# A change to a kernel

A Trainium2 kernel in Tile. Each change is traced through the code before it is run; then its result is given, and at the end why.

## The inputs

From the reference program:

~~~python
D_MODEL = 2048
BATCH = 1
SEQ = 256
DEPTH = 2
HEAD_DIM = 128
MIX_WIDTH = D_MODEL
A_HEADS = 4
A_NOPE = 128
A_ROPE = 64
A_V = 128
Q_LORA_RANK = 448
KV_LORA_RANK = 512
B_HEADS = 6
B_KV_HEADS = 2
B_GROUP = B_HEADS // B_KV_HEADS
GRID_W = 64
C_HEADS = 6
C_BRANCHES = ((128, 1), (512, 4), (2048, 16))
D_FF = 4 * D_MODEL
ROPE_THETA = 10000.0
Q_BLOCK = 128
EPS = 1e-6
NEG_INF = -1e30
IN_SIZES = (Q_LORA_RANK, KV_LORA_RANK, A_ROPE,
            B_HEADS * HEAD_DIM, B_KV_HEADS * HEAD_DIM, B_KV_HEADS * HEAD_DIM,
            C_HEADS * HEAD_DIM, C_HEADS * HEAD_DIM, C_HEADS * HEAD_DIM)
IN_WIDTH = sum(IN_SIZES)
OUT_SIZES = (A_HEADS * A_V, B_HEADS * HEAD_DIM, C_HEADS * HEAD_DIM)
kernel_name = "hymba_style_mla_gqa2d_dilated_encoder"
_drawn_inputs = setup_inputs
def setup_inputs(seed: int = 0) -> dict:
    key = jax.random.key(seed)
    ks = jax.random.split(key, 16)
    f32 = jnp.float32
    def nrm(k, shape, scale):
        return jax.random.normal(k, shape, f32) * scale
    def gain(k, shape):
        return 1.0 + 0.02 * jax.random.normal(k, shape, f32)
    return {
        "x": jax.random.normal(ks[0], (BATCH, SEQ, D_MODEL), f32),
        "ln1_g": gain(ks[1], (DEPTH, D_MODEL)),
        "w_in": nrm(ks[2], (DEPTH, D_MODEL, IN_WIDTH), D_MODEL ** -0.5),
        "g_q_a": gain(ks[3], (DEPTH, Q_LORA_RANK)),
        "w_uq": nrm(ks[4], (DEPTH, Q_LORA_RANK, A_HEADS * (A_NOPE + A_ROPE)), Q_LORA_RANK ** -0.5),
        "g_kv_a": gain(ks[5], (DEPTH, KV_LORA_RANK)),
        "w_ukv": nrm(ks[6], (DEPTH, KV_LORA_RANK, A_HEADS * (A_NOPE + A_V)), KV_LORA_RANK ** -0.5),
        "g_qn_b": gain(ks[7], (DEPTH, HEAD_DIM)),
        "g_kn_b": gain(ks[8], (DEPTH, HEAD_DIM)),
        "g_out": gain(ks[9], (DEPTH, MIX_WIDTH)),
        "w_out": nrm(ks[10], (DEPTH, MIX_WIDTH, D_MODEL), MIX_WIDTH ** -0.5),
        "ln2_g": gain(ks[11], (DEPTH, D_MODEL)),
        "w_ff1": nrm(ks[12], (DEPTH, D_MODEL, D_FF), D_MODEL ** -0.5),
        "w_ff2": nrm(ks[13], (DEPTH, D_FF, D_MODEL), D_FF ** -0.5),
        "ln_f_g": gain(ks[14], (D_MODEL,)),
    }
def setup_inputs(seed=0):
    import zlib
    import numpy as np
    out = dict(_drawn_inputs(seed))
    spreads = {}
    factors = {'g_q_a': 8.0,
     'g_kv_a': 4.593,
     'g_qn_b': 6.376,
     'g_kn_b': 6.73,
     'g_out': 2.99,
     'ln2_g': 3.117,
     'ln_f_g': 2.822}
    for name, (base, spread) in spreads.items():
        noise = np.random.default_rng([zlib.crc32(name.encode()), seed]).standard_normal(out[name].shape)
        drawn = base * np.exp(spread * noise) if base else spread * noise
        out[name] = __import__('jax').numpy.asarray(drawn.astype(out[name].dtype))
    for name, factor in factors.items():
        out[name] = (out[name] * factor).astype(out[name].dtype)
    return out
~~~

## The kernel

This version passes the check below.

~~~python
import math
from collections import defaultdict
from contextlib import ExitStack
import concourse.bass as bass
import concourse.tile as tile
from concourse import mybir
from concourse.masks import make_identity
from concourse._compat import with_exitstack
F32 = mybir.dt.float32
F32R = mybir.dt.float32r
AF = mybir.ActivationFunctionType
ALU = mybir.AluOpType
AX = mybir.AxisListType
PSUM = bass.MemoryType.PSUM
P = 128
T = 256
D = 2048
KT = 16
DEPTH = 2
EPS = 1e-6
NG = 58
HL_BUFS = 5
RAW_BUFS = 3
WARM = 12
def split_chunks(u, n):
    if u == 0:
        return [512, 512, 1024]
    return [n] if n <= 1024 else [n // 2, n // 2]
GROUP = {"s": 0, "a": 0, "b": 0, "u": 1, "v": 0, "c": 0, "o": 2, "p": 2, "w": 2, "f": 3, "g": 4}
NGROUP = 5
def layer_units():
    names = [f"s{c}" for c in range(4)] + [f"a{m}" for m in range(4, 8)]
    names += ["b0", "b1", "un", "b2", "b3", "ur", "b4", "b5", "uk", "b6", "b7", "uv"]
    names += [f"v{k}" for k in range(8)]
    names += [f"c{m}" for m in range(12)]
    names += [f"o{m}" for m in range(8)]
    names += [f"p{m}" for m in range(8, 16)]
    names += [f"w{j}" for j in range(4)]
    for q in range(4):
        names += [f"f{16 * q + m}" for m in range(16)]
        names += [f"g{16 * q + m}" for m in range(16)]
    cols = {"ur": 1024, "o": 1280, "w": 1536}
    return [(n, cols.get(n, cols.get(n[0], 2048))) for n in names]
UNITS = layer_units()
POS = {n: i for i, (n, _) in enumerate(UNITS)}
X2_ORDER = list(range(8, 16)) + list(range(8))
@with_exitstack
def kernel_body(
    ctx: ExitStack,
    tc: tile.TileContext,
    xin: bass.AP,
    ws: list,
    gains: bass.AP,
    tabs: bass.AP,
    out: bass.AP,
):
    nc = tc.nc
    pe, act, dve, pool, sp = nc.tensor, nc.scalar, nc.vector, nc.gpsimd, nc.sync
    ctx.enter_context(tc.manual_schedule())
    const = ctx.enter_context(tc.tile_pool(name="const", bufs=1))
    sb = ctx.enter_context(tc.tile_pool(name="sb", bufs=1))
    ps = ctx.enter_context(tc.tile_pool(name="ps", bufs=1, space=PSUM))
    uid = [0]
    def nm(s):
        uid[0] += 1
        return f"{s}_{uid[0]}"
    def ring(dt=F32):
        return sb.tile([P, 512], dt, tag="ring", name=nm("ring"), bufs=26)
    def hxt():
        return sb.tile([P, 512], F32R, tag="hx", name=nm("hx"), bufs=16)
    def t1k():
        return sb.tile([P, T], F32, tag="t", name=nm("t"), bufs=6)
    def z2():
        return sb.tile([P, 512], F32, tag="z2", name=nm("z2"), bufs=4)
    def stat(n):
        return sb.tile([P, n], F32, tag=f"st{n}", name=nm("st"), bufs=8)
    def accbank():
        return ps.tile([P, 512], F32, tag="acc", name=nm("acc"), bufs=4)
    def attbank():
        return ps.tile([P, 512], F32, tag="att", name=nm("att"), bufs=3)
    units = [(l,) + u for l in range(DEPTH) for u in UNITS]
    chunks = []
    unit_chunks = []
    off = defaultdict(int)
    unit_src = []
    for u, (l, name, n) in enumerate(units):
        ids = []
        g = l * NGROUP + GROUP[name[0]]
        unit_src.append((g, off[g], n))
        off[g] += P * n
        o = 0
        for c in split_chunks(u, n):
            ids.append(len(chunks))
            chunks.append((u, o, c))
            o += c
        unit_chunks.append(ids)
    raw_t, hi_t, lo_t = {}, {}, {}
    loaded = [0]
    splitted = [0]
    def load_part(u, c0, c1):
        g, o, n = unit_src[u]
        if c0 == 0:
            raw_t[u] = sb.tile([P, 2048], F32, tag="raw", name=nm("raw"), bufs=RAW_BUFS)
        src = ws[g][o:o + P * n].rearrange("(p n) -> p n", n=n)
        sp.dma_start(out=raw_t[u][:, c0:c1], in_=src[:, c0:c1])
    def load_to(u):
        while loaded[0] < min(u, len(units)):
            load_part(loaded[0], 0, unit_src[loaded[0]][2])
            loaded[0] += 1
    def split_to(c):
        while splitted[0] < min(c, len(chunks)):
            k = splitted[0]
            u, o, n = chunks[k]
            load_to(u + 1)
            t = raw_t[u][:, o:o + n]
            hi = sb.tile([P, 1024], F32R, tag="hi", name=nm("hi"), bufs=HL_BUFS)
            lo = sb.tile([P, 1024], F32R, tag="lo", name=nm("lo"), bufs=HL_BUFS)
            act.activation(out=hi[:, :n], in_=t, func=AF.Copy)
            dve.tensor_tensor(out=lo[:, :n], in0=t, in1=hi[:, :n].bitcast(F32), op=ALU.subtract)
            hi_t[k], lo_t[k] = hi, lo
            splitted[0] += 1
            if k == unit_chunks[u][-1]:
                load_to(u + 1 + RAW_BUFS)
    ones = const.tile([P, P], F32, name="ones")
    pool.memset(ones, 1.0)
    small = ps.tile([P, 512], F32, name="small")
    for _ in range(WARM):
        pe.matmul(small[:, :P], ones, ones, start=True, stop=True)
    g_sb = const.tile([P, 2 * NG + 16], F32, name="g_sb")
    act.dma_start(out=g_sb, in_=gains)
    warm = const.tile([P, 1], F32, name="warm")
    act.activation(out=warm, in_=ones[:, 0:1], func=AF.Exp)
    xt = [const.tile([P, 2 * T], F32, name=f"xt{g}") for g in range(8)]
    parts = [(0, 0, 512), (0, 512, 1024), (0, 1024, 2048), (1, 0, 1024), (1, 1024, 2048), (2, 0, 1024),
             (2, 1024, 2048)]
    for g in range(8):
        sp.dma_start(out=xt[g], in_=xin[g])
        if g == 0:
            load_part(*parts.pop(0))
        if parts:
            load_part(*parts.pop(0))
    loaded[0] = RAW_BUFS
    ones_r = const.tile([P, P], F32R, name="ones_r")
    pool.tensor_copy(out=ones_r, in_=ones)
    ident = const.tile([P, P], F32, name="ident")
    make_identity(nc, ident)
    nhalf = const.tile([P, 16], F32, name="nhalf")
    pool.memset(nhalf, -0.5)
    def xs(m):
        return xt[m // 2][:, (m % 2) * T:(m % 2 + 1) * T]
    def gcol(l, base, k):
        c = l * NG + base + k
        return g_sb[:, c:c + 1]
    G_LN1, G_LN2, G_OUT, G_QA, G_KVA, G_QN, G_KN = 0, 16, 32, 48, 52, 56, 57
    def scaled_split(dst, src, g):
        act.activation(out=dst[:, :T], in_=src, func=AF.Copy, scale=g)
        dve.scalar_tensor_tensor(out=dst[:, T:], in0=src, scalar=g, in1=dst[:, :T].bitcast(F32),
                                 op0=ALU.mult, op1=ALU.subtract)
    def new_acc():
        return sb.tile([P, T], F32, tag="sacc", name=nm("sacc"), bufs=3)
    def add_sq(acc, src, first, n=P):
        if first:
            pool.tensor_tensor(out=acc[:n], in0=src, in1=src, op=ALU.mult)
            return
        s = sb.tile([P, 512], F32, tag="sq", name=nm("sq"), bufs=2)
        pool.tensor_tensor(out=s[:n, :T], in0=src, in1=src, op=ALU.mult)
        pool.tensor_tensor(out=acc[:n], in0=acc[:n], in1=s[:n, :T], op=ALU.add)
    nsum = [0]
    def sums_tile():
        nsum[0] += 1
        c = 16 * (nsum[0] % 8)
        return small[:, c:c + 16]
    def token_sums(b, col, src):
        for tb in range(2):
            pe.matmul(b[:, col + tb:col + tb + 1], src[:, tb * P:(tb + 1) * P], ones[:, 0:1],
                      start=True, stop=True)
    def rsqrt_mean(sums, n, w):
        ms = stat(w)
        r = stat(w)
        dve.tensor_scalar(out=ms, in0=sums, scalar1=1.0 / n, scalar2=EPS, op0=ALU.mult, op1=ALU.add)
        pool.tensor_tensor(out=r, in0=ms, in1=nhalf[:, :w], op=ALU.pow)
        return r
    def bcast_diag(r):
        d = sb.tile([P, 512], F32R, tag="sq", name=nm("diag"), bufs=2)
        for i in range(2):
            dve.tensor_scalar(out=d[:, i * P:(i + 1) * P], in0=ident, scalar1=r[:, i:i + 1], scalar2=None,
                              op0=ALU.mult)
        for i in range(2):
            dve.scalar_tensor_tensor(out=d[:, T + i * P:T + (i + 1) * P], in0=ident, scalar=r[:, i:i + 1],
                                     in1=d[:, i * P:(i + 1) * P].bitcast(F32), op0=ALU.mult, op1=ALU.subtract)
        return d
    def bcast_mm(d, b=None):
        if b is None:
            b = small[:, T:]
        pe.matmul(b, ones_r, d[:, :T], start=True, stop=False)
        pe.matmul(b, ones_r, d[:, T:], start=False, stop=True)
        return b
    def bcast_copy(b):
        t = rb_tile()
        act.activation(out=t, in_=b, func=AF.Copy)
        return t
    def rb_tile():
        return sb.tile([P, T], F32, tag="rb", name=nm("rb"), bufs=2)
    def zevac(acc, dst):
        t = t1k()
        act.activation(out=t, in_=acc[:, T:], func=AF.Copy)
        dve.tensor_tensor(out=dst, in0=acc[:, :T], in1=t, op=ALU.add)
    def resid3(acc, m):
        t = t1k()
        act.activation(out=t, in_=acc[:, T:], func=AF.Copy)
        dve.tensor_tensor(out=xs(m), in0=acc[:, :T], in1=xs(m), op=ALU.add)
        pool.tensor_tensor(out=xs(m), in0=xs(m), in1=t, op=ALU.add)
    def resid(acc, m):
        dve.tensor_tensor(out=xs(m), in0=acc[:, :T], in1=xs(m), op=ALU.add)
        dve.tensor_tensor(out=xs(m), in0=acc[:, T:], in1=xs(m), op=ALU.add)
    sched = defaultdict(list)
    nslots = len(units)
    per_layer = nslots // DEPTH
    slot_pe = {}
    slot_ev = {}
    def wtile(i, t, w=P):
        o = t * w
        for c in unit_chunks[i]:
            n = chunks[c][2]
            if o < n:
                return hi_t[c][:, o:o + w], lo_t[c][:, o:o + w]
            o -= n
    def mm_tile(i, t0, srcs, acc):
        n = len(srcs)
        for k in range(n):
            h, lo = wtile(i, t0 + k)
            s = srcs[k]
            pe.matmul(acc, h, s, start=k == 0, stop=False)
            pe.matmul(acc[:, T:], lo, s[:, :T], start=False, stop=k == n - 1)
    def layer(l):
        base = l * per_layer
        st = layer_state[l]
        def at(name, pos, f, d=0):
            i = POS[name] if isinstance(name, str) else name
            sched[base + i + d, pos].append(f)
        def define(name, f, e):
            slot_pe[base + POS[name]], slot_ev[base + POS[name]] = f, e
        hx = st["hx"]
        def load_tables():
            st["ta"] = ring()
            act.dma_start(out=st["ta"], in_=tabs[0])
            st["tb"] = ring()
            act.dma_start(out=st["tb"], in_=tabs[1])
        def gain_tables():
            for k, gi in (("tbq", G_QN), ("tbk", G_KN)):
                t = ring()
                dve.tensor_scalar(out=t, in0=st["tb"], scalar1=gcol(l, gi, 0), scalar2=None, op0=ALU.mult)
                st[k] = t
        def rope32(z, tab):
            zc = z.rearrange("p (a t) -> p a t", t=T)
            t2 = z2()
            c = tab[:, 0:T].unsqueeze(1).to_broadcast([P, 2, T])
            s_ = tab[:, T:2 * T].unsqueeze(1).to_broadcast([P, 2, T])
            v2 = t2.rearrange("p (a t) -> p a t", t=T)
            for eng, d, s in ((dve, 96, 64), (pool, 0, 32), (pool, 32, 0), (pool, 64, 96)):
                eng.tensor_tensor(out=v2[d:d + 32], in0=zc[s:s + 32], in1=s_[s:s + 32], op=ALU.mult)
            pool.tensor_tensor(out=zc, in0=zc, in1=c, op=ALU.mult)
            return z, t2
        def rope_add(t1, t2):
            dve.tensor_tensor(out=t1, in0=t1, in1=t2, op=ALU.add)
            return t1
        def split_tile(z, eng):
            hi, lo = ring(F32R), ring(F32R)
            act.activation(out=hi, in_=z, func=AF.Copy)
            eng.tensor_tensor(out=lo, in0=z, in1=hi.bitcast(F32), op=ALU.subtract)
            return hi, lo
        def gemm_acc(name, t0, srcs, acc=None):
            if acc is None:
                acc = accbank()
            mm_tile(base + POS[name], t0, srcs, acc)
            return acc
        at("s1", "post", load_tables)
        at("s3", "post", gain_tables)
        def a_ev(m, acc):
            st["z", m] = t1k()
            zevac(acc, st["z", m])
        def a_hi(m):
            z = st["z", m]
            d = ring(F32R)
            st.setdefault("cq" if m < 4 else "ckv", []).append(d)
            g = gcol(l, G_QA, m) if m < 4 else gcol(l, G_KVA, m - 4)
            act.activation(out=d[:, :T], in_=z, func=AF.Copy, scale=g)
        def a_lo(m):
            z = st["z", m]
            d = st["cq"][m] if m < 4 else st["ckv"][m - 4]
            g = gcol(l, G_QA, m) if m < 4 else gcol(l, G_KVA, m - 4)
            dve.scalar_tensor_tensor(out=d[:, T:], in0=z, scalar=g, in1=d[:, :T].bitcast(F32),
                                     op0=ALU.mult, op1=ALU.subtract)
            if m == 3:
                st["kr"] = sb.tile([P, T], F32, tag="kr", name=nm("kr"), bufs=1)
                dve.tensor_copy(out=st["kr"][64:128], in_=z[64:128])
        def a_sq(m):
            z = st["z", m]
            if m % 4 == 0:
                st["accq" if m < 4 else "acckv"] = new_acc()
            if m == 3:
                add_sq(st["accq"], z[0:64], False, 64)
            else:
                add_sq(st["accq" if m < 4 else "acckv"], z, m % 4 == 0)
        for m in range(8):
            for f in (a_hi, a_lo, a_sq):
                at("s3" if m < 4 else f"a{m}", "post", lambda f=f, m=m: f(m), 1)
        def mk_s(c):
            def f():
                if c == 0:
                    st["accs"] = [accbank() for _ in range(4)]
                for k in range(4):
                    s = hx[4 * c + k]
                    for m in range(4):
                        h, lo = wtile(base + POS[f"s{c}"], 4 * k + m)
                        a = st["accs"][m]
                        pe.matmul(a, h, s, start=c + k == 0, stop=False)
                        pe.matmul(a[:, T:], lo, s[:, :T], start=False, stop=c + k == 6)
            def e():
                if c == 3:
                    for m in range(4):
                        a_ev(m, st["accs"][m])
            define(f"s{c}", f, e)
        def mk_a(m):
            def f():
                st["acc"] = gemm_acc(f"a{m}", 0, hx, attbank() if m < 6 else None)
            define(f"a{m}", f, lambda: a_ev(m, st["acc"]))
        for m in range(4):
            mk_s(m)
            mk_a(4 + m)
        def sums(key, *srcs):
            def f():
                b = st["sum_" + key] = sums_tile()
                for i, s in enumerate(srcs):
                    token_sums(b, 2 * i, s())
            return f
        def diag(key):
            def f():
                st["diag"] = bcast_diag(st[key])
            return f
        def bmm():
            st["bc"] = bcast_mm(st["diag"])
        def bcp(key):
            def f():
                st[key] = bcast_copy(st["bc"])
            return f
        def r1_fin():
            r1 = st["r1"] = rsqrt_mean(st["sum_x"][:, 0:2], D, 2)
            st["r1sq"], st["r1h"] = stat(2), stat(2)
            dve.tensor_tensor(out=st["r1sq"], in0=r1, in1=r1, op=ALU.mult)
            dve.tensor_scalar(out=st["r1h"], in0=r1, scalar1=1.0 / math.sqrt(128), scalar2=None, op0=ALU.mult)
        at("a6", "ext", sums("x", lambda: st["accx"]))
        at("a7", "pre", r1_fin)
        at("a7", "post", diag("r1"))
        at("a7", "ext", bmm)
        at("b0", "pre", bcp("r1b"))
        def kpe():
            z, ta = st["kr"], st["ta"]
            k = ring(F32R)
            t1, t2 = t1k(), t1k()
            pool.tensor_tensor(out=t1[64:128], in0=z[64:128], in1=ta[64:128, 0:T], op=ALU.mult)
            dve.tensor_tensor(out=t2[64:96], in0=z[96:128], in1=ta[96:128, T:], op=ALU.mult)
            dve.tensor_tensor(out=t2[96:128], in0=z[64:96], in1=ta[64:96, T:], op=ALU.mult)
            dve.tensor_tensor(out=t1[64:128], in0=t1[64:128], in1=t2[64:128], op=ALU.add)
            dve.tensor_tensor(out=t1[64:128], in0=t1[64:128], in1=st["r1b"][64:128], op=ALU.mult)
            dve.tensor_copy(out=t1[0:64], in_=t1[64:128])
            act.activation(out=k[:, :T], in_=t1, func=AF.Copy)
            dve.tensor_tensor(out=k[:, T:], in0=t1, in1=k[:, :T].bitcast(F32), op=ALU.subtract)
            st["kpe"] = k
        at("b0", "post", kpe)
        def rq_fin():
            b = st["sum_q"]
            t, r = stat(4), stat(4)
            dve.scalar_tensor_tensor(out=t[:, 0:2], in0=b[:, 0:2], scalar=1.0 / 448, in1=st["r1sq"],
                                     op0=ALU.mult, op1=ALU.mult)
            dve.scalar_tensor_tensor(out=t[:, 2:4], in0=b[:, 2:4], scalar=1.0 / 512, in1=st["r1sq"],
                                     op0=ALU.mult, op1=ALU.mult)
            dve.tensor_scalar(out=t, in0=t, scalar1=EPS, scalar2=None, op0=ALU.add)
            pool.tensor_tensor(out=r, in0=t, in1=nhalf[:, :4], op=ALU.pow)
            st["rq_r"] = r
        def rq_fin2():
            r = st["rq_r"]
            st["rqh"], st["rkv"] = stat(2), stat(2)
            dve.scalar_tensor_tensor(out=st["rqh"], in0=r[:, 0:2], scalar=1.0 / math.sqrt(192), in1=st["r1"],
                                     op0=ALU.mult, op1=ALU.mult)
            dve.tensor_tensor(out=st["rkv"], in0=r[:, 2:4], in1=st["r1"], op=ALU.mult)
        at("b0", "ext", sums("q", lambda: st["accq"], lambda: st["acckv"]))
        at("b1", "pre", rq_fin)
        at("b1", "post", rq_fin2)
        at("b1", "post", diag("rkv"))
        at("b1", "ext", bmm)
        at("un", "pre", bcp("rkvb"))
        def mk_b(m):
            def f():
                st["acc"] = gemm_acc(f"b{m}", 0, hx)
            def e():
                if m == 0:
                    st["bq"] = []
                    st["ssb"] = stat(16)
                if m % 2 == 0:
                    st["zb"] = z2()
                zevac(st["acc"], st["zb"][:, (m % 2) * T:(m % 2 + 1) * T])
            define(f"b{m}", f, e)
        for m in range(8):
            mk_b(m)
        def b_sq():
            s = st["sqb"] = sb.tile([P, 512], F32, tag="sq", name=nm("sq"), bufs=2)
            pool.tensor_tensor(out=s, in0=st["zb"], in1=st["zb"], op=ALU.mult)
        def b_rope(p):
            st["br", p] = rope32(st["zb"], st["tbq"] if p < 3 else st["tbk"])
        def b_rope2(p):
            z = rope_add(*st["br", p])
            if p < 3:
                st["bq"].append(split_tile(z, pool))
            else:
                st["zk"] = z
        def b_sum_copy(p):
            dve.tensor_copy(out=st["ssb"][:, 4 * p:4 * p + 4], in_=st["sum_b"][:, 0:4])
        for p, name in enumerate(("un", "ur", "uk", "uv")):
            at(name, "pre", b_sq)
            at(name, "mid", lambda p=p: b_rope(p))
            at(name, "pre", lambda p=p: b_rope2(p), 2)
            at(name, "ext", sums("b", lambda: st["sqb"], lambda: st["sqb"][:, T:]))
            at(name, "pre", lambda p=p: b_sum_copy(p), 1)
        def rb_fin():
            ssv = st["ssb"].rearrange("p (h t) -> p h t", t=2)
            t, r = stat(16), stat(16)
            tv = t.rearrange("p (h t) -> p h t", t=2)
            r1sq = st["r1sq"].unsqueeze(1).to_broadcast([P, 8, 2])
            dve.scalar_tensor_tensor(out=tv, in0=ssv, scalar=1.0 / 128, in1=r1sq, op0=ALU.mult, op1=ALU.mult)
            dve.tensor_scalar(out=t, in0=t, scalar1=EPS, scalar2=None, op0=ALU.add)
            pool.tensor_tensor(out=r, in0=t, in1=nhalf[:, :16], op=ALU.pow)
            st["rb_r"] = r
        def rb_fin2():
            rv = st["rb_r"].rearrange("p (h t) -> p h t", t=2)
            r1 = st["r1"].unsqueeze(1)
            rs = st["rbh"] = stat(16)
            rsv = rs.rearrange("p (h t) -> p h t", t=2)
            dve.scalar_tensor_tensor(out=rsv[:, 0:6], in0=rv[:, 0:6], scalar=1.0 / math.sqrt(128),
                                     in1=r1.to_broadcast([P, 6, 2]), op0=ALU.mult, op1=ALU.mult)
            dve.tensor_tensor(out=rsv[:, 6:8], in0=rv[:, 6:8], in1=r1.to_broadcast([P, 2, 2]), op=ALU.mult)
            st["rk0"], st["rk1"] = rs[:, 12:14], rs[:, 14:16]
        def kb_diag():
            st["kd"] = [bcast_diag(st["rk0"]), bcast_diag(st["rk1"])]
        def kb_mm():
            b = st["kb"] = attbank()
            for j in range(2):
                bcast_mm(st["kd"][j], b[:, j * T:(j + 1) * T])
        def kb_scale():
            dve.tensor_tensor(out=st["zk"], in0=st["kb"], in1=st["zk"], op=ALU.mult)
            st["bq"].append(split_tile(st["zk"], dve))
        at("v0", "pre", rb_fin)
        at("v1", "post", rb_fin2)
        at("v1", "post", kb_diag)
        at("v1", "ext", kb_mm)
        at("v2", "pre", kb_scale)
        def un_pe():
            st["accs"] = [gemm_acc("un", 4 * h, st["cq"]) for h in range(4)]
        def un_ev(j):
            d = st["zq", j] = sb.tile([P, 512], F32, tag="pp", name=nm("zq"), bufs=5)
            for k in range(2):
                zevac(st["accs"][2 * j + k], d[:, k * T:(k + 1) * T])
        def un_split(j):
            st.setdefault("qn", []).append(split_tile(st["zq", j], pool))
        def ur_pe():
            st["accs"] = [gemm_acc("ur", 4 * j, st["cq"]) for j in range(2)]
        def ur_ev():
            st["zr"] = z2()
            for k in range(2):
                zevac(st["accs"][k], st["zr"][:, k * T:(k + 1) * T])
        def ur_rope():
            st["qrr"] = rope32(st["zr"], st["ta"])
        def ur_rope2():
            st["qr"] = split_tile(rope_add(*st["qrr"]), dve)
        def uk_pe():
            st["accs"] = [gemm_acc("uk", 4 * h, st["ckv"]) for h in range(4)]
        def uk_ev(j):
            d = st["zq", j] = sb.tile([P, 512], F32, tag="pp", name=nm("zq"), bufs=5)
            for k in range(2):
                s = d[:, k * T:(k + 1) * T]
                zevac(st["accs"][2 * j + k], s)
                pool.tensor_tensor(out=s, in0=s, in1=st["rkvb"], op=ALU.mult)
        def uk_split(j):
            st.setdefault("kn", []).append(split_tile(st["zq", j], pool))
        def v_mm(name, srcs, k0, kt):
            for k in range(4):
                h, lo = wtile(base + POS[name], k, 512)
                s = srcs[k0 + k]
                first, last = k0 + k == 0, k0 + k == kt - 1
                for tb in range(2):
                    a = st["accv"][tb]
                    sh = s[:, tb * P:(tb + 1) * P]
                    sl = s[:, T + tb * P:T + (tb + 1) * P]
                    pe.matmul(a, sh, h, start=first, stop=False)
                    pe.matmul(a, sh, lo, start=False, stop=False)
                    pe.matmul(a, sl, h, start=False, stop=last)
        def v_ev(scale):
            vs = [(ring(F32R), ring(F32R)) for _ in range(2)]
            for tb in range(2):
                act.activation(out=vs[tb][0], in_=st["accv"][tb], func=AF.Copy, scale=scale[:, tb:tb + 1])
            for tb in range(2):
                dve.scalar_tensor_tensor(out=vs[tb][1], in0=st["accv"][tb], scalar=scale[:, tb:tb + 1],
                                         in1=vs[tb][0].bitcast(F32), op0=ALU.mult, op1=ALU.subtract)
            return vs
        def uv_pe():
            st["accv"] = [accbank(), accbank()]
            v_mm("uv", st["ckv"], 0, 4)
        def uv_ev():
            st["va"] = v_ev(st["rkv"])
        define("un", un_pe, lambda: un_ev(1))
        at("un", "post", lambda: un_ev(0))
        for j in range(2):
            at("b2", "mid", lambda j=j: un_split(j))
            at("b6", "mid", lambda j=j: uk_split(j))
        define("ur", ur_pe, ur_ev)
        define("uk", uk_pe, lambda: uk_ev(1))
        at("uk", "post", lambda: uk_ev(0))
        define("uv", uv_pe, uv_ev)
        at("b5", "mid", ur_rope)
        at("b6", "pre", ur_rope2)
        def mk_v(k):
            def f():
                if k % 4 == 0:
                    st["accv"] = [accbank(), accbank()]
                v_mm(f"v{k}", hx, (k % 4) * 4, 16)
            def e():
                if k % 4 == 3:
                    st.setdefault("v", []).append(v_ev(st["r1"]))
            define(f"v{k}", f, e)
        for k in range(8):
            mk_v(k)
        def c_tables():
            src = ring()
            act.dma_start(out=src, in_=tabs[2])
            st["tc"] = src
            st["mask"] = ring()
            act.dma_start(out=st["mask"], in_=tabs[3])
        def c_tables2():
            st["cc"], st["sc"] = ring(), ring()
            for t, o in ((st["cc"], 0), (st["sc"], T)):
                src = st["tc"][:, o:o + T]
                dve.tensor_copy(out=t[:, :T], in_=src)
                dve.tensor_tensor(out=t[:, T:], in0=src, in1=st["r1b"], op=ALU.mult)
        at("uv", "post", c_tables)
        at("v2", "post", c_tables2)
        def mk_c(m):
            def f():
                st["acc"] = gemm_acc(f"c{m}", 0, hx)
            def e():
                if m == 0:
                    st["cqk"] = []
                if m % 2 == 0:
                    st["zc"] = z2()
                zevac(st["acc"], st["zc"][:, (m % 2) * T:(m % 2 + 1) * T])
            define(f"c{m}", f, e)
        def c_rope():
            z = st["zc"]
            t2 = z2()
            for d, s in ((0, 64), (64, 0)):
                pool.tensor_tensor(out=t2[d:d + 64], in0=z[s:s + 64], in1=st["sc"][s:s + 64], op=ALU.mult)
            pool.tensor_tensor(out=z, in0=z, in1=st["cc"], op=ALU.mult)
            st["crr"] = z, t2
        def c_rope2():
            st["crr"] = rope_add(*st["crr"])
        def c_rope3():
            st["cqk"].append(split_tile(st["crr"], pool))
        for m in range(12):
            mk_c(m)
        for h in range(6):
            at(POS["c0"] + 2 * h + 2, "pre", c_rope)
            at(POS["c0"] + 2 * h + 2, "post", c_rope2)
            at(POS["c0"] + 2 * h + 3, "pre", c_rope3)
        def mm3(o, a, b, asl, bsl, start, stop):
            pe.matmul(o, a[0][asl], b[0][bsl], start=start, stop=False)
            pe.matmul(o, a[0][asl], b[1][bsl], start=False, stop=False)
            pe.matmul(o, a[1][asl], b[0][bsl], start=False, stop=stop)
        def s_mm(g, h, hs):
            b = hs["s"] = attbank()
            every = slice(None)
            for tb in range(2):
                o = b[:, tb * T:(tb + 1) * T]
                def cols(c0, n=P):
                    return slice(c0, c0 + n)
                if g == "A":
                    c0 = (h % 2) * T
                    r = slice((h % 2) * 64, (h % 2) * 64 + 64)
                    kp = st["kpe"]
                    mm3(o, st["qn"][h // 2], st["kn"][h // 2], (every, cols(c0 + tb * P)), (every, cols(c0, T)),
                        True, False)
                    mm3(o, st["qr"], (kp[:, :T], kp[:, T:]), (r, cols((h // 2) * T + tb * P)), (r, cols(0, T)),
                        False, True)
                elif g == "B":
                    mm3(o, st["bq"][h // 2], st["bq"][3], (every, cols((h % 2) * T + tb * P)),
                        (every, cols((h // 3) * T, T)), True, True)
                else:
                    mm3(o, st["cqk"][h], st["cqk"][h], (every, cols(tb * P)), (every, cols(T, T)), True, True)
        def s_max(g, h, hs):
            p = hs["p"] = sb.tile([P, 512], F32, tag="pp", name=nm("p"), bufs=5)
            b = hs["s"]
            mx, nb = stat(2), stat(2)
            pv, bv = p.rearrange("p (a t) -> p a t", t=T), b.rearrange("p (a t) -> p a t", t=T)
            if g == "C":
                for tb in range(2):
                    dve.scalar_tensor_tensor(out=pv[:, tb], in0=bv[:, tb], scalar=st["r1h"][:, tb:tb + 1],
                                             in1=st["mask"][:, tb * T:(tb + 1) * T], op0=ALU.mult, op1=ALU.add)
                dve.tensor_reduce(out=mx, in_=pv, axis=AX.X, op=ALU.max)
                dve.tensor_scalar(out=nb, in0=mx, scalar1=-1.0, scalar2=None, op0=ALU.mult)
                hs["sc"], hs["src"] = None, p
            else:
                sc = st["rqh"] if g == "A" else st["rbh"][:, 2 * h:2 * h + 2]
                dve.tensor_reduce(out=mx, in_=bv, axis=AX.X, op=ALU.max)
                dve.scalar_tensor_tensor(out=nb, in0=mx, scalar=-1.0, in1=sc, op0=ALU.mult, op1=ALU.mult)
                hs["sc"], hs["src"] = sc, b
            hs["nb"] = nb
        def s_exp(hs):
            den = hs["den"] = stat(2)
            sc = hs["sc"]
            for tb in range(2):
                act.activation(out=hs["p"][:, tb * T:(tb + 1) * T], in_=hs["src"][:, tb * T:(tb + 1) * T],
                               func=AF.Exp, bias=hs["nb"][:, tb:tb + 1],
                               scale=1.0 if sc is None else sc[:, tb:tb + 1], accum_out=den[:, tb:tb + 1])
        def s_norm(hs):
            rec = stat(2)
            dve.reciprocal(out=rec, in_=hs["den"])
            for tb in range(2):
                o = hs["p"][:, tb * T:(tb + 1) * T]
                dve.tensor_scalar(out=o, in0=o, scalar1=rec[:, tb:tb + 1], scalar2=None, op0=ALU.mult)
        def transp(hs):
            b = hs["tb"] = attbank()
            p = hs["p"]
            for kb in range(2):
                for tb in range(2):
                    pe.transpose(b[:, kb * T + tb * P:kb * T + (tb + 1) * P],
                                 p[:, tb * T + kb * P:tb * T + (kb + 1) * P], ident)
        def t_copy(hs):
            hi, lo = hs["pt"] = [sb.tile([P, 512], F32R, tag="pp", name=nm("pt"), bufs=5) for _ in range(2)]
            act.activation(out=hi, in_=hs["tb"], func=AF.Copy)
            dve.tensor_tensor(out=lo, in0=hs["tb"], in1=hi.bitcast(F32), op=ALU.subtract)
        def pv_mm(g, h, hs):
            b = hs["pv"] = attbank()
            every = slice(None)
            for kb in range(2):
                if g == "A":
                    v, c = st["va"][kb], h
                elif g == "B":
                    v, c = st["v"][0][kb], h // 3
                else:
                    v, c = st["v"][(2 + h) // 4][kb], (2 + h) % 4
                mm3(b[:, :T], v, hs["pt"], (every, slice(c * P, (c + 1) * P)), (every, slice(kb * T, (kb + 1) * T)),
                    kb == 0, kb == 1)
        def o_ev(g, h, hs):
            o = sb.tile([P, T], F32, tag="o", name=nm("o"), bufs=6)
            act.activation(out=o, in_=hs["pv"][:, :T], func=AF.Copy)
            if h == 0:
                st["o" + g] = []
                st["acc" + g] = new_acc()
            add_sq(st["acc" + g], o, h == 0)
            st["o" + g].append(o)
        heads = [("A", h, POS["b7"] + h) for h in range(4)]
        heads += [("B", h, POS["v2"] + h) for h in range(6)]
        heads += [("C", h, POS["c3"] + 2 * h) for h in range(6)]
        for (g, h, s) in heads:
            hs = {}
            at(s + 2, "ext", lambda g=g, h=h, hs=hs: pv_mm(g, h, hs))
            at(s + 1, "ext", lambda hs=hs: transp(hs))
            at(s, "ext", lambda g=g, h=h, hs=hs: s_mm(g, h, hs))
            at(s + 3, "pre", lambda g=g, h=h, hs=hs: o_ev(g, h, hs))
            at(s + 2, "pre", lambda hs=hs: t_copy(hs))
            at(s + 1, "pre", lambda g=g, h=h, hs=hs: s_max(g, h, hs))
            at(s + 1, "mid", lambda hs=hs: s_exp(hs))
            at(s + 1, "mid", lambda hs=hs: s_norm(hs))
        def grp_fin(g, n):
            st["r" + g] = rsqrt_mean(st["sum_" + g][:, 0:2], n, 2)
        def grp_mix(g, h, kt):
            o = st["o" + g][h]
            dve.scalar_tensor_tensor(out=o, in0=o, scalar=gcol(l, G_OUT, kt), in1=st["rb" + g], op0=ALU.mult,
                                     op1=ALU.mult)
            d = ring(F32R)
            act.activation(out=d[:, :T], in_=o, func=AF.Copy)
            pool.tensor_tensor(out=d[:, T:], in0=o, in1=d[:, :T].bitcast(F32), op=ALU.subtract)
            st.setdefault("mixed", {})[kt] = d
        for (g, name, n, k0, per) in (("A", "v4", 4, 0, 2), ("B", "c3", 6, 4, 2), ("C", "o4", 6, 10, 3)):
            s = POS[name]
            at(s, "ext", sums(g, lambda g=g: st["acc" + g]))
            at(s + 1, "pre", lambda g=g, n=n: grp_fin(g, n * P))
            at(s + 1, "post", diag("r" + g))
            at(s + 1, "ext", bmm)
            at(s + 2, "pre", bcp("rb" + g))
            for h in range(n):
                at(s + 2 + h // per, "post", lambda g=g, h=h, kt=k0 + h: grp_mix(g, h, kt))
        def x_hi(m, nst, gbase, nl):
            if gbase is None:
                return
            d = hxt()
            act.activation(out=d[:, :T], in_=xs(m), func=AF.Copy, scale=gcol(nl, gbase, m))
            nst["hx"].append(d)
        def x_lo(m, nst, gbase, nl):
            if gbase is None:
                return
            d = nst["hx"][m if gbase == G_LN1 else X2_ORDER.index(m)]
            dve.scalar_tensor_tensor(out=d[:, T:], in0=xs(m), scalar=gcol(nl, gbase, m),
                                     in1=d[:, :T].bitcast(F32), op0=ALU.mult, op1=ALU.subtract)
        def x_sq(m, first, nst, gbase):
            if first:
                nst["accx"] = new_acc()
            s = nst["accx"] if first else sb.tile([P, 512], F32, tag="sq", name=nm("sq"), bufs=2)
            act.activation(out=s[:, :T], in_=xs(m), func=AF.Square)
            if gbase is None and m == KT - 1:
                nst["sq"] = s
            elif not first:
                pool.tensor_tensor(out=nst["accx"], in0=nst["accx"], in1=s[:, :T], op=ALU.add)
            if gbase is None:
                c = DEPTH * NG + m
                dve.tensor_scalar(out=xs(m), in0=xs(m), scalar1=g_sb[:, c:c + 1], scalar2=None, op0=ALU.mult)
        def next_x(name, ms, first, nst, gbase, nl):
            if name is None:
                for m in ms:
                    x_hi(m, nst, gbase, nl)
                for m in ms:
                    x_lo(m, nst, gbase, nl)
                for m in ms:
                    x_sq(m, False, nst, gbase)
                return
            for m in ms:
                at(name, "post", lambda m=m: x_hi(m, nst, gbase, nl), 1)
                at(name, "post", lambda m=m: x_lo(m, nst, gbase, nl), 1)
                at(name, "post", lambda m=m: x_sq(m, first, nst, gbase), 1)
        st2 = {"hx": []}
        def mk_o(m):
            def f():
                st["acc"] = gemm_acc(f"o{m}", 0, [st["mixed"][k] for k in range(10)])
            define(f"o{m}", f, lambda: resid(st["acc"], m))
        def mk_p(m):
            def f():
                st["acc"] = gemm_acc(f"p{m}", 0, [st["mixed"][k] for k in range(16)])
            define(f"p{m}", f, lambda: resid3(st["acc"], m))
            next_x(f"p{m}", [m], m == 8, st2, G_LN2, l)
        def mk_w(j):
            def f():
                st["accs"] = [gemm_acc(f"w{j}", 6 * k, [st["mixed"][10 + c] for c in range(6)]) for k in range(2)]
            def e():
                for k in range(2):
                    (resid if j == 3 else resid3)(st["accs"][k], 2 * j + k)
                if j == 3:
                    next_x(None, [6, 7], False, st2, G_LN2, l)
            define(f"w{j}", f, e)
            if j < 3:
                next_x(f"w{j}", [2 * j, 2 * j + 1], False, st2, G_LN2, l)
        for m in range(8):
            mk_o(m)
        for m in range(8, 16):
            mk_p(m)
        for j in range(4):
            mk_w(j)
        def mk_f(i):
            m = i % 16
            def f():
                st2["acc", m] = gemm_acc(f"f{i}", 0, st2["hx"])
            def ev():
                acc = st2.pop(("acc", m))
                if m == 0:
                    st2["u"] = []
                z = t1k()
                zevac(acc, z)
                dve.scalar_tensor_tensor(out=z, in0=z, scalar=0.0, in1=st2["r2b"], op0=ALU.max, op1=ALU.mult)
                d = ring(F32R)
                act.activation(out=d[:, :T], in_=z, func=AF.Square)
                pool.tensor_tensor(out=z, in0=z, in1=z, op=ALU.mult)
                dve.tensor_tensor(out=d[:, T:], in0=z, in1=d[:, :T].bitcast(F32), op=ALU.subtract)
                st2["u"].append(d)
            if i < 2:
                define(f"f{i}", f, lambda: None)
                at("f2", "post", ev)
            else:
                define(f"f{i}", f, ev)
        def r2_sum():
            st2["sum"] = sums_tile()
            token_sums(st2["sum"], 0, st2["accx"])
        def r2_fin():
            st["r2"] = rsqrt_mean(st2["sum"][:, 0:2], D, 2)
        def r2_cp():
            st2["r2b"] = bcast_copy(st["bc"])
        at("f0", "ext", r2_sum)
        at("f1", "pre", r2_fin)
        at("f1", "post", diag("r2"))
        at("f1", "ext", bmm)
        at("f2", "pre", r2_cp)
        def mk_g(i):
            q, m = divmod(i, 16)
            def f():
                st["acc"] = gemm_acc(f"g{i}", 0, st2["u"])
            nxt = (layer_state[l + 1], G_LN1, l + 1) if l + 1 < DEPTH else (final_state, None, None)
            def e():
                resid(st["acc"], m)
                if i == 63:
                    next_x(None, [m], False, *nxt)
            define(f"g{i}", f, e)
            if 48 <= i < 63:
                next_x(f"g{i}", [m], m == 0, *nxt)
        for i in range(64):
            mk_f(i)
            mk_g(i)
    layer_state = [{"hx": []} for _ in range(DEPTH)]
    final_state = {}
    for l in range(DEPTH):
        layer(l)
    st0 = layer_state[0]
    st0["accx"] = new_acc()
    def first_x(m):
        d = hxt()
        scaled_split(d, xs(m), gcol(0, G_LN1, m))
        st0["hx"].append(d)
        add_sq(st0["accx"], xs(m), m == 0)
    for m in range(8):
        first_x(m)
        if m % 2:
            split_to((m + 1) // 2 + 1)
    for i, m0 in ((0, 8), (1, 12)):
        for m in range(m0, m0 + 4):
            sched[i, "pre" if m < m0 + 2 else "mid"].append(lambda m=m: first_x(m))
    def run(i, pos):
        for f in sched.pop((i, pos), ()):
            f()
    for i in range(nslots):
        slot_pe[i]()
        run(i, "pre")
        target = unit_chunks[i][0] + HL_BUFS + (2 if i == 0 else 0)
        if i + 1 < nslots:
            target = max(target, unit_chunks[i + 1][-1] + 1)
        split_to(min(target, splitted[0] + 1))
        run(i, "mid")
        split_to(target)
        run(i, "post")
        slot_ev[i]()
        run(i, "ext")
    assert not sched
    b = sums_tile()
    for tb in range(2):
        for k, src in enumerate((final_state["accx"], final_state["sq"])):
            pe.matmul(b[:, tb:tb + 1], src[:, tb * P:(tb + 1) * P], ones[:, 0:1], start=k == 0, stop=k == 1)
    r = rsqrt_mean(b[:, 0:2], D, 2)
    rps = bcast_mm(bcast_diag(r))
    for j in (0, 6, 1, 2, 7, 3, 4, 5):
        if j == 6:
            rsb = bcast_copy(rps)
        vv = xt[j].rearrange("p (a t) -> p a t", t=T)
        if j >= 6:
            pool.tensor_tensor(out=vv, in0=vv, in1=rsb.unsqueeze(1).to_broadcast([P, 2, T]), op=ALU.mult)
        else:
            dve.tensor_tensor(out=vv, in0=vv, in1=rps.unsqueeze(1).to_broadcast([P, 2, T]), op=ALU.mult)
        q = act if j % 2 else sp
        q.dma_start(out=out[j], in_=xt[j])
def _tables():
    import numpy as np
    def inv(dim):
        e = -np.arange(0, dim, 2, dtype=np.float32) / np.float32(dim)
        return np.power(10000.0, e.astype(np.float64)).astype(np.float32)
    pos = np.arange(T, dtype=np.float32)
    row = np.repeat(np.arange(T // 64, dtype=np.float32), 64)
    col = np.tile(np.arange(64, dtype=np.float32), T // 64)
    p = np.arange(P)
    def cs(ang, second):
        a = ang.astype(np.float64)
        s = np.sin(a)
        s[second] = -s[second]
        return np.concatenate([np.cos(a), s], axis=1).astype(np.float32)
    i64 = inv(64)[p % 32][:, None]
    ta = cs(i64 * pos[None, :], p % 64 >= 32)
    tb = cs(i64 * np.where((p < 64)[:, None], row[None, :], col[None, :]).astype(np.float32), p % 64 >= 32)
    tcc = cs(inv(128)[p % 64][:, None] * pos[None, :], p >= 64)
    i = np.arange(T)[:, None]
    j = np.arange(T)[None, :]
    d = j - i
    cnt = np.zeros((T, T))
    for w, dil in ((128, 1), (512, 4), (2048, 16)):
        cnt += (d % dil == 0) & (np.abs(d) // dil <= w // (2 * dil))
    mk = np.where(cnt > 0, np.log(np.maximum(cnt, 1)), -1e30).astype(np.float32)
    mk = np.concatenate([mk[:P], mk[P:]], axis=1)
    return np.ascontiguousarray(np.stack([ta, tb, tcc, mk]))
def _weights(inp):
    import numpy as np
    parts = [[] for _ in range(DEPTH * NGROUP)]
    def mcols(w, starts, kt):
        blk = [w[:, s:s + P].reshape(kt, P, P).transpose(1, 0, 2).reshape(P, kt * P) for s in starts]
        return np.concatenate(blk, axis=1)
    def put_in(g, a):
        parts[g].append(np.ascontiguousarray(a).reshape(-1))
    for l in range(DEPTH):
        win, wuq, wukv = inp["w_in"][l], inp["w_uq"][l], inp["w_ukv"][l]
        wo, f1, f2 = inp["w_out"][l], inp["w_ff1"][l], inp["w_ff2"][l]
        first = np.concatenate([win[:, :448], win[:, 960:1024]], axis=1)
        b_cols = [1024 + P * i for i in range(6)] + [1792, 1920]
        c_cols = [s for h in range(6) for s in (2304 + P * h, 3072 + P * h)]
        vcat = np.concatenate([win[:, 2048:2304], win[:, 3840:4608]], axis=1)
        uq = np.concatenate([wuq, np.zeros((64, wuq.shape[1]), wuq.dtype)], axis=0)
        uqr = np.concatenate([uq[:, h * 192 + 128:h * 192 + 192] for h in range(4)], axis=1)
        uv = np.concatenate([wukv[:, h * 256 + 128:h * 256 + 256] for h in range(4)], axis=1)
        f1p = f1.reshape(KT, P, -1)[X2_ORDER].reshape(D, -1)
        for name, n in UNITS:
            kind = name[0]
            i = int(name[1:]) if kind != "u" else 0
            def put(a, g=l * NGROUP + GROUP[kind]):
                put_in(g, a)
            if kind == "s":
                put(first[i * 512:(i + 1) * 512].reshape(4, P, 512).transpose(1, 0, 2).reshape(P, 2048))
            elif kind == "a":
                put(mcols(win, [448 + P * (i - 4)], 16))
            elif kind == "b":
                put(mcols(win, [b_cols[i]], 16))
            elif kind == "c":
                put(mcols(win, [c_cols[i]], 16))
            elif name == "un":
                put(mcols(uq, [h * 192 for h in range(4)], 4))
            elif name == "ur":
                put(mcols(uqr, [0, P], 4))
            elif name == "uk":
                put(mcols(wukv, [h * 256 for h in range(4)], 4))
            elif name == "uv":
                put(uv.reshape(4, P, 512).transpose(1, 0, 2).reshape(P, 2048))
            elif kind == "v":
                blk = vcat[(i % 4) * 512:(i % 4 + 1) * 512, (i // 4) * 512:(i // 4 + 1) * 512]
                put(blk.reshape(4, P, 512).transpose(1, 0, 2).reshape(P, 2048))
            elif kind == "o":
                put(mcols(wo[:1280], [P * i], 10))
            elif kind == "p":
                put(mcols(wo, [P * i], 16))
            elif kind == "w":
                put(mcols(wo[1280:], [2 * P * i, 2 * P * i + P], 6))
            elif kind == "f":
                put(mcols(f1p, [P * i], 16))
            elif kind == "g":
                q, m = divmod(i, 16)
                put(mcols(f2[q * D:(q + 1) * D], [P * m], 16))
    return [np.concatenate(p) for p in parts]
def _gains(inp):
    import numpy as np
    cols = []
    for l in range(DEPTH):
        cols += [inp["ln1_g"][l].reshape(16, P).T, inp["ln2_g"][l].reshape(16, P).T,
                 inp["g_out"][l].reshape(16, P).T]
        qa = inp["g_q_a"][l]
        cols.append(np.concatenate([qa, np.zeros(64, qa.dtype)]).reshape(4, P).T)
        cols.append(inp["g_kv_a"][l].reshape(4, P).T)
        cols += [inp["g_qn_b"][l].reshape(P, 1), inp["g_kn_b"][l].reshape(P, 1)]
    cols.append(inp["ln_f_g"].reshape(16, P).T)
    return np.ascontiguousarray(np.concatenate(cols, axis=1))
def kernel(**inputs):
    import numpy as np
    import concourse.bacc as bacc
    from concourse.bass_utils import run_bass_kernel_spmd
    inp = {k: np.asarray(v) for k, v in inputs.items()}
    x = inp["x"][0]
    arrays = {
        "xin": np.ascontiguousarray(x.T.reshape(8, 2, P, T).transpose(0, 2, 1, 3).reshape(8, P, 2 * T)),
        "gains": _gains(inp),
        "tabs": _tables(),
    }
    for i, w in enumerate(_weights(inp)):
        arrays[f"w{i}"] = w
    nc = bacc.Bacc("TRN2", target_bir_lowering=False, num_devices=1)
    a = {n: nc.dram_tensor(f"in_{n}_dram", v.shape, mybir.dt.from_np(v.dtype), kind="ExternalInput").ap()
         for n, v in arrays.items()}
    o = nc.dram_tensor("out_0_dram", (8, P, 2 * T), F32, kind="ExternalOutput").ap()
    ws = [a[f"w{i}"] for i in range(DEPTH * NGROUP)]
    with tile.TileContext(nc) as tc:
        kernel_body(tc, a["xin"], ws, a["gains"], a["tabs"], o)
    r = run_bass_kernel_spmd(nc, [{f"in_{n}_dram": v for n, v in arrays.items()}], core_ids=[0])
    o = r.results[0]["out_0_dram"].reshape(8, P, 2, T).transpose(3, 0, 2, 1).reshape(1, T, D)
    return np.ascontiguousarray(o)
~~~

## The check

Each version is built for the chip and then run in the instruction-level simulator with its race detector on. The run must end, and the outputs must be finite and agree with the reference within bounds. A version can fail by a data race, a semaphore race, a deadlock, NaN or inf, wrong values, a read of memory that it has not written, or a refusal by the build. The simulator fills memory that was never written with NaN and refuses most reads of bytes that still belong to an earlier tile. Tile gives a tile its slot at its first write; tiles of one tag take their slots in the order in which the code first writes them, while other ready work may be reordered; a deadlock over slots is found when the kernel is built.

## Change 1, to the kernel above

~~~diff
--- before.py
+++ after.py
@@ -351,9 +351,9 @@
             dve.tensor_scalar(out=st["r1h"], in0=r1, scalar1=1.0 / math.sqrt(128), scalar2=None, op0=ALU.mult)
         at("a6", "ext", sums("x", lambda: st["accx"]))
         at("a7", "pre", r1_fin)
-        at("a7", "post", diag("r1"))
-        at("a7", "ext", bmm)
-        at("b0", "pre", bcp("r1b"))
+        at("b0", "pre", diag("r1"))
+        at("b0", "ext", bmm)
+        at("b1", "pre", bcp("r1b"))
         def kpe():
             z, ta = st["kr"], st["ta"]
             k = ring(F32R)
@@ -367,7 +367,7 @@
             act.activation(out=k[:, :T], in_=t1, func=AF.Copy)
             dve.tensor_tensor(out=k[:, T:], in0=t1, in1=k[:, :T].bitcast(F32), op=ALU.subtract)
             st["kpe"] = k
-        at("b0", "post", kpe)
+        at("b1", "post", kpe)
         def rq_fin():
             b = st["sum_q"]
             t, r = stat(4), stat(4)
@@ -387,9 +387,9 @@
         at("b0", "ext", sums("q", lambda: st["accq"], lambda: st["acckv"]))
         at("b1", "pre", rq_fin)
         at("b1", "post", rq_fin2)
-        at("b1", "post", diag("rkv"))
-        at("b1", "ext", bmm)
-        at("un", "pre", bcp("rkvb"))
+        at("un", "pre", diag("rkv"))
+        at("un", "ext", bmm)
+        at("b2", "pre", bcp("rkvb"))
         def mk_b(m):
             def f():
                 st["acc"] = gemm_acc(f"b{m}", 0, hx)
@@ -450,8 +450,8 @@
             dve.tensor_tensor(out=st["zk"], in0=st["kb"], in1=st["zk"], op=ALU.mult)
             st["bq"].append(split_tile(st["zk"], dve))
         at("v0", "pre", rb_fin)
-        at("v1", "post", rb_fin2)
-        at("v1", "post", kb_diag)
+        at("v1", "pre", rb_fin2)
+        at("v1", "mid", kb_diag)
         at("v1", "ext", kb_mm)
         at("v2", "pre", kb_scale)
         def un_pe():
@@ -679,15 +679,16 @@
             act.activation(out=d[:, :T], in_=o, func=AF.Copy)
             pool.tensor_tensor(out=d[:, T:], in0=o, in1=d[:, :T].bitcast(F32), op=ALU.subtract)
             st.setdefault("mixed", {})[kt] = d
-        for (g, name, n, k0, per) in (("A", "v4", 4, 0, 2), ("B", "c3", 6, 4, 2), ("C", "o4", 6, 10, 3)):
+        for (g, name, n, k0, per) in (("A", "v4", 4, 0, 2), ("B", "c2", 6, 4, 2), ("C", "o4", 6, 10, 3)):
             s = POS[name]
             at(s, "ext", sums(g, lambda g=g: st["acc" + g]))
             at(s + 1, "pre", lambda g=g, n=n: grp_fin(g, n * P))
-            at(s + 1, "post", diag("r" + g))
-            at(s + 1, "ext", bmm)
-            at(s + 2, "pre", bcp("rb" + g))
+            d = 0 if g == "C" else 1
+            at(s + 1 + d, "pre" if d else "post", diag("r" + g))
+            at(s + 1 + d, "ext", bmm)
+            at(s + 2 + d, "pre", bcp("rb" + g))
             for h in range(n):
-                at(s + 2 + h // per, "post", lambda g=g, h=h, kt=k0 + h: grp_mix(g, h, kt))
+                at(s + 2 + d + h // per, "post", lambda g=g, h=h, kt=k0 + h: grp_mix(g, h, kt))
         def x_hi(m, nst, gbase, nl):
             if gbase is None:
                 return
~~~

### Trace

1. The diff, hunk by hunk.
 - r1 chain: `diag("r1")` goes from a7 post to b0 pre, `bmm` from a7 ext to b0 ext, and `bcp("r1b")` from b0 pre to b1 pre. It touches tag `sq` (2 slots), `small[:, T:]` and tag `rb` (2 slots).
 - `kpe`: b0 post to b1 post. It touches tags `t` and `ring`, plus `kr`.
 - rkv chain: diag to un pre, `bmm` to un ext, `bcp("rkvb")` to b2 pre. Same tags.
 - `rb_fin2` and `kb_diag`: v1 post to v1 pre and v1 mid. They touch `st16` and two `sq` slots.
 - Group chain: B's anchor goes from c3 to c2. For A and B `d = 1`, which delays the diagonal, broadcast, copy and `grp_mix` by one slot and moves the diagonal to "pre". C keeps `d = 0`. It touches `sq`, `small`, `rb`, `ring`, tag `o` (6 slots) and `st2`.

2. r1 chain. `r1_fin` still runs at a7 pre, so `st["r1"]` exists before b0 pre. The diagonal takes one `sq` slot and is read by `bmm` at b0 ext. In between, `a_sq(7)` at b0 post takes the other `sq` slot, and the Pool reads it back directly. Two slots suffice. In b0 ext, `bmm` is registered before `sums("q", ...)`; one writes `small[:, T:]` and the other columns below 128. `bcp` at b1 pre reads the broadcast before the next `bmm`, now at un ext. Does anything read `r1b` before b1 pre? Its readers are `kpe` (b1 post) and `c_tables2` (v2 post). Closed.

3. `kpe` at b1. `kr` is written by `a_lo(3)` after s3 and is not rewritten until layer 1. `ta` was loaded after s1. `t1` and `t2` are taken in program order and freed within the function. `kpe` in `st` is first read by `s_mm` for A at b7. Closed.

4. rkv chain. `rq_fin2` at b1 post writes `rkv`, before un pre. In un pre the diagonal is registered ahead of `b_sq`, so diagonal and `sqb` hold both `sq` slots until un ext, where `bmm` and then `sums("b", ...)` read them. Does a third `sq` tile come earlier? Nothing at un mid or post requests one, and the next `b_sq` is at ur pre, three slots on. `rkvb` is first read in `uk_ev`, long after b2. Closed.

5. `rb_fin2` and `kb_diag`. `rb_r` is made by `rb_fin` at v0 pre. The two diagonals at v1 mid take both `sq` slots until `kb_mm` at v1 ext. `o_ev("A", 0)` at v1 pre calls `add_sq` with `first`, which takes no `sq` tile; `o_ev("A", 1)` at v2 pre takes one after `kb_mm`. Closed.

6. Group sums. The last A head has s = b7+3. The order is b7, uv, v0, v1, so s = v1 and `o_ev("A", 3)` runs at v4 pre, before the v4 ext sums. The last B head has s = v7 and `o_ev("B", 5)` runs at v7+3 = c2 pre, before the new c2 ext sums. So moving B's anchor to c2 reads a complete `accB`. B then has fin at c3 pre, diagonal at c4 pre, `bmm` at c4 ext, copy at c5 pre, mixes at c5, c6, c7; copy and mixes fall where they did before. C is untouched.

7. Group A now has fin at v5 pre, diagonal at v6 pre, `bmm` at v6 ext, copy at v7 pre. With s + 2 + d = v7 and `per` 2, mixes 0 and 1 run at v7 post and mixes 2 and 3 at c0 post. Formerly they ran at v6 post and v7 post. B had its anchor pulled in to compensate; A did not. `r1b` was last read at v2 post, before `rbA` is first written at v7 pre, so the `rb` tag is fine. In `st2`, `rA` lives one slot longer beside r1, r1sq, r1h and the mx, nb, den, rec of one head: 8 of 8 slots, with mx released before the next head's mx. That closes too.

8. What holds an `o` tile? `o = sb.tile([P, T], F32, tag="o", ..., bufs=6)` is written in `o_ev`; its last readers are in `grp_mix`: DVE scales it in place, then `act.activation(out=d[:, :T], in_=o, func=AF.Copy)`, then a Pool subtraction. The slots by hand:
 - v1, v2, v3, v4 pre: A0 to A3, four slots.
 - v5 pre: B0, the fifth.
 - v6 pre: B1, the sixth. All six are occupied.
 - v7 pre: B2 needs a seventh unless an A tile is gone.
 Before the change A0 and A1 ended at v6 post, just in time for B2 at v7 pre. After it, A0 is last read at v7 post.

9. Can B2 get a slot? Its first write is `act.activation(out=o, in_=hs["pv"][:, :T], func=AF.Copy)` on ScalarE at v7 pre. It must wait for A0's release, and A0's release needs the ScalarE copy inside `grp_mix("A", 0, 0)` at v7 post. That copy is later on the same engine. The Trainium skill states that ScalarE's queue is strict FIFO, so the later copy cannot pass the blocked write. `bcp("rbA")` is also a ScalarE instruction at v7 pre, registered after the heads loop and so behind `o_ev`; DVE's scaling of A0 waits for it too. The cycle is: B2's write waits for A0's release, which waits for a ScalarE copy placed behind B2's write.

10. Could reordering escape it? Tags keep first-write order, so B2 is the next `o` tile. `rbA` and mix 0 do not depend on B2 by data, so a freely reordering scheduler could move them forward. But the kernel enters `tc.manual_schedule()`, whose name points to the written order being kept. What it does internally is not printed, and that is the remaining doubt. With program order the cycle is certain, already in layer 0.

11. The C tiles, briefly: C0 is at c6 pre, and B0 and B1 end at c5 post, as before. C's mixes keep their place. No second shortage appears, and no uninitialised read or wrong operand was found.

12. Weighing. The broadcasts, diagonals, `sq`, `rb` and statistics all close. The one fault is tag `o`: six slots are full when B2 is first written at v7 pre, and the first release stands later in the order, at v7 post, on the same ScalarE queue. The forecast is a slot deadlock found when the kernel is built.

Verdict before the run: it deadlocks (chance of passing: 9 in 100).

### Result

The version deadlocked.

~~~text
DeadlockException: Deadlock detected!
Tile o_428_2038 (needed by I-2039, InstActivation from kernel.py::653) is waiting for a slot of tag 'o' of pool 'sb' (bufs=6); all of that tag's slots are held by o_310_1541, o_332_1640, o_351_1720, o_374_1804, o_391_1880, o_410_1957.
Tile raw_438_2058 (needed by I-2059, InstDMACopy from kernel.py::105) is waiting for a slot of tag 'raw' of pool 'sb' (bufs=3); all of that tag's slots are held by raw_383_1822, raw_402_1901, raw_420_1980.
If the tiles on a line above must be live at the same time, raise bufs= for their tag or give some of them another tag.
  line 966, in kernel: with tile.TileContext(nc) as tc:
~~~

## Trying a fix

Steps 8 and 9 found this fault. The message's `o_428_2038` is B2, waiting while the six listed `o` tiles hold `bufs=6`; `raw_438_2058` is likely stalled behind it. Group A alone must regain `d = 0`; a seventh slot barely misses the 208 KiB.

~~~diff
--- before.py
+++ after.py
@@ -684,5 +684,5 @@
             at(s, "ext", sums(g, lambda g=g: st["acc" + g]))
             at(s + 1, "pre", lambda g=g, n=n: grp_fin(g, n * P))
-            d = 0 if g == "C" else 1
+            d = 1 if g == "B" else 0
             at(s + 1 + d, "pre" if d else "post", diag("r" + g))
             at(s + 1 + d, "ext", bmm)
~~~

Group A mixes heads 0 and 1 at v6 post, ahead of B2's write at v7 pre, so two `o` slots are free by then. B keeps its earlier anchor and later broadcast, with mixes at c5 to c7; B0 and B1 end before C0 at c6 pre. The r1, rkv and `kb_diag` moves stay. Their `sq`, `rb` and `st2` counts close. The remaining risk is a fault that the deadlock hid, such as in reads of `small` after another matmul starts there. Chance of passing: 93 in 100.

The patched version passed the check.

The run confirms the forecast in the simulator (the patched version was not run on a chip). The patch cures the fault but gives up group A's delay. "must regain `d = 0`" is too strong: the count asks only that the mix of each A tile stand ahead of the B write that takes its slot, the first being B2's at v7 pre. "later broadcast" is wrong by slots: B's `bmm` was at c4 ext already. The kept hunks were not tested singly.

## Why change 1 failed

The deciding rule, one slot per live tile given at first write, comes from the check's text. Under `tc.manual_schedule()`, a first write must not wait for a release that stands behind it on its own engine, or that needs, through other engines, work that stands behind it. The original kernel was protected by placing group A's copy at v6 pre and mixes 0 and 1 at v6 post, one slot before B2.

On a chip. The build stops while the instructions are being ordered, so no program exists and nothing reaches a chip.

The trace in hindsight. The forecast was right. Steps 8 and 9 decided it, and the message's six holders match the count.

Step 7 is false in its total, "8 of 8 slots": `r1sq` is last read in `rb_fin` at v0 pre, so at v6 it no longer holds a slot. Of the tiles that step lists, at most seven can be live. The conclusion that `st2` suffices is unaffected, and the patched version no longer has that longer life of `rA`.

Step 10 rested on the name `tc.manual_schedule()`, whose workings are not printed; the deadlock settles that doubt, since no reordering rescued the build. The trace did not foresee the blocked `raw` tile, which is likely a consequence.

To carry over. When a change delays the last reader of a tag's tiles by one slot, recount the live tiles at every later first write, and check that the release neither stands behind that write on the same engine's queue nor waits, through other engines, for work behind that write.
